# A change to a kernel

A Trainium2 kernel in raw Bass. Each change is traced through the code before it is run; then its result is given, and at the end why.

## The inputs

From the reference program:

~~~python
D_MODEL = 1024
BATCH = 1
SEQ = 256
DEPTH = 1
CHUNK = 64
Q_BLOCK = 128
HEAD_DIM = 64
D_MIX = D_MODEL
SB_HEADS = 8
SB_WIDTH = SB_HEADS * HEAD_DIM
RW_WIDTH = D_MIX - SB_WIDTH
RW_HEADS = RW_WIDTH // HEAD_DIM
DECAY_LORA = 64
AAA_LORA = 64
GATE_LORA = 128
RW_PROJ = 3 * RW_WIDTH + DECAY_LORA + AAA_LORA + GATE_LORA
PROJ_WIDTH = 3 * SB_WIDTH + RW_PROJ
D_FF = 2816
FFN_HALF = 0.5
RMS_EPS = 1e-6
LNX_EPS = 64e-5
GRID_W = 64
CTX_LEN = 256
A_HEADS = 8
A_KV_HEADS = 2
A_GROUPS = A_HEADS // A_KV_HEADS
B_HEADS = 8
B_KV_HEADS = 2
B_GROUPS = B_HEADS // B_KV_HEADS
WINDOW = 128
BLOCK = 128
ROPE_THETA = 10000.0
CONV_WIDTH = 3
LN_EPS = 1e-5
QK_EPS = 1e-6
N_MOD = 6
DEEPNORM_ALPHA = (2.0 * DEPTH) ** 0.25
DEEPNORM_BETA = (8.0 * DEPTH) ** -0.25
OFF_QA = 0
OFF_KA = OFF_QA + A_HEADS * HEAD_DIM
OFF_VA = OFF_KA + A_KV_HEADS * HEAD_DIM
OFF_QB = OFF_VA + A_KV_HEADS * HEAD_DIM
OFF_KB = OFF_QB + B_HEADS * HEAD_DIM
OFF_VB = OFF_KB + B_KV_HEADS * HEAD_DIM
def setup_inputs(seed=0):
    out = dict(first_inputs(seed))
    for name, value in second_inputs(seed + 1).items():
        if name != "x":
            out[name + "_2"] = value
    return out
def setup_inputs(seed=0):
    import zlib
    import numpy as np
    out = dict(_drawn_inputs(seed))
    spreads = {}
    factors = {'sb_q_norm': 4.313,
     'sb_k_norm': 4.529,
     'rw_w2': 6.397,
     'rw_a0': 4.218,
     'rw_k_k': 5.569,
     'rw_k_a': 3.489,
     'rw_ln_w': 4.018,
     'rw_ln_b': 8.0,
     'norm_ffn2': 3.541,
     'ctx_2': 8.0,
     'c_ctx_2': 5.106,
     'b_mod_2': 6.092,
     'b_in_2': 8.0,
     'attn_sink_2': 8.0,
     'q_norm_g_2': 8.0,
     'k_norm_g_2': 8.0,
     'w_branch_b_2': 3.617,
     'ln1_b_2': 2.872,
     'conv_b_2': 8.0,
     'ln2_b_2': 2.851}
    for name, (base, spread) in spreads.items():
        noise = np.random.default_rng([zlib.crc32(name.encode()), seed]).standard_normal(out[name].shape)
        drawn = base * np.exp(spread * noise) if base else spread * noise
        out[name] = jnp.asarray(drawn.astype(out[name].dtype))
    for name, factor in factors.items():
        out[name] = (out[name] * factor).astype(out[name].dtype)
    return out
~~~

## The kernel

This version passes the check below. Parts that the changes do not touch are left out, as marked.

~~~python
from contextlib import ExitStack
import concourse.bass as bass
from concourse import mybir
F32 = mybir.dt.float32
F32R = mybir.dt.float32r
BF16 = mybir.dt.bfloat16
ALU = mybir.AluOpType
ACT = mybir.ActivationFunctionType
ds = bass.ds
P = 128
SEQ = 256
TB = SEQ // P
D = 1024
KT = D // P
HALF = D // 2
D_FF = 2816
PAIRS = D_FF // (2 * P)
# ... lines 18 to 24 stand in the diff
B_OUT1 = B_MOD + N_MOD
B_CTX = B_OUT1 + N_OUT
B_FFN2 = B_CTX + N_CTX
B_WIN2 = B_FFN2 + N_FFN
B_BRANCH = B_WIN2 + N_WIN2
# ... lines 30 to 35 stand in the diff
N_SPLIT = N_SLABS - N_MOD
RMS_EPS = 1e-6
# ... lines 38 to 40 left out
DEEPNORM_ALPHA = 2.0 ** 0.25
HEAD = 64
# ... lines 43 to 49 stand in the diff
                  ("w0", 4), ("a0", 4), ("kk", 4), ("ka", 4), ("rk", 4), ("lnw", 4), ("lnb", 4),
                  ("c", 2 * KT), ("bmod", 48), ("b2", 26), ("qg", 1), ("kg", 1), ("conv", 16 * (PAIRS + 1))):
    V[_name] = _at
    _at += _n
N_VEC = _at
C_ALL = {"ident": (0, 128), "ones": (128, 128), "heads": (256, 64), "spread": (320, 512)}
N_ALL = 832
C_MIX = {"mask2": (0, 256), "lower": (256, 128), "same16": (384, 128), "only32": (512, 128), "only64": (640, 128),
         "suffix": (768, 128), "minus": (896, 128), "sbmask": (1024, 384), "sbneg": (1408, 384),
         "block": (1792, 128), "mean": (1920, 128), "chunk": (2048, 256)}
N_MIX = 2304
# ... lines 61 to 67 stand in the diff
            return where.enter_context(nc.sbuf_tensor(name, shape, dt))
        def sem(name):
            return stack.enter_context(nc.semaphore(name))
        stage = sb("stage", [P, RING, SLAB])
        X = sb("x_res", [P, TB, D])
        HF = sb("h_full", [P, KT, SEQ])
        VEC = sb("vec", [P, N_VEC])
        CA = sb("c_all_sb", [P, N_ALL])
        ZERO = sb("zero", [P, 512], BF16)
        MODV = sb("mod_v", [P, 48, 2])
        SC = sb("silu_c", [P, KT, 2])
        BN = sb("bn", [P, TB, 2, 6])
        SM = sb("small", [P, 128])
        EPS = sb("eps", [P, 4])
        MODP = sb("mod_p", [P, 48, 2])
        ident = CA[:, 0:128]
        ones = CA[:, 128:256]
        def spread(j):
            return CA[0:16, 320 + j * 128:448 + j * 128]
        def heads(j):
            return CA[:, 256 + 16 * j:272 + 16 * j]
        w_mix = ExitStack()
        ANV = sb("anv", [P, TB, 8, 128], where=w_mix)
        BTOK = sb("b_tok", [P, TB, 512], where=w_mix)
        KTOK = sb("k_tok", [P, TB, 512], where=w_mix)
        VTOK = sb("v_tok", [P, TB, 512], where=w_mix)
        NR = sb("n_r", [P, 16, 256], where=w_mix)
        MB = sb("m_b", [P, 16, 256], where=w_mix)
# ... lines 96 to 127 left out
        T = [[sb(f"t{lane}_{n}", [P, 4, 128], where=a_mix) for n in range(7)] for lane in range(2)]
# ... lines 129 to 132 left out
        CM = sb("c_mix_sb", [P, N_MIX], where=a_mix)
        LORA = sb("lora", [P, 2, 512], where=a_mix)
        ET = sb("e_t", [P, 2, 4, HEAD], where=a_mix)
        ST = sb("s_t", [P, 3, 4, HEAD], where=a_mix)
        DL = sb("d_l", [P, 4, 4], where=a_mix)
        KA1 = sb("k_a1", [P, 4], where=a_mix)
        RN = sb("r_n", [16, 2, SEQ], where=a_mix)
        a_mix.close()
        a_att = ExitStack()
        KALL = sb("k_all", [P, 2, 2 * SEQ], where=a_att)
        VALL = sb("v_all", [P, 4, 256], where=a_att)
        ROW = sb("row", [P, 2 * D], where=a_att)
        ROWS = sb("row_small", [P, 264], where=a_att)
        GB = sb("gate_b", [P, 2, D], where=a_att)
        CT = sb("c_att_sb", [P, N_ATT], where=a_att)
        ffn = ExitStack()
        XS = sb("x_s", [P, TB, D], where=ffn)
        SG = sb("s_g", [P, 2, 2, SEQ], where=ffn)
# ... lines 151 to 158 stand in the diff
        DG = sb("d_g", [P, 2, 4, 128], where=ffn)
        ffn.close()
        att = ExitStack()
        GT = sb("gate_t", [P, 16, SEQ], where=att)
        QR = sb("q_raw", [P, 10, SEQ], where=att)
        att2 = ExitStack()
# ... lines 165 to 180 left out
        PS = stack.enter_context(nc.psum_tensor("psum", [P, 8, 512], F32))
        stage_ready = [sem(f"stage_ready{n}") for n in range(RING)]
        stage_free = [sem(f"stage_free{n}") for n in range(RING)]
# ... lines 184 to 187 left out
        hidden_done = sem("hidden_done")
        hid_hi = sem("hid_hi")
# ... lines 190 to 205 left out
        mix_loaded = sem("mix_loaded")
# ... lines 207 to 218 left out
        gate_copied = sem("gate_copied")
# ... lines 220 to 230 left out
        o_ready = sem("o_ready")
        o_copied = sem("o_copied")
# ... lines 233 to 239 stand in the diff
        y_step = sem("y_step")
        cat_ready = sem("cat_ready")
# ... lines 242 to 247 stand in the diff
        gate_diag = sem("gate_diag")
        gate_rows = sem("gate_rows")
# ... lines 250 to 284 left out
        def mixc(name):
            a, n = C_MIX[name]
            return CM[:, a:a + n]
        def vcol(name, j=0):
            return VEC[:, V[name] + j:V[name] + j + 1]
        def over(ap, n, at=1):
            return ap.unsqueeze(at).broadcast_to([P, n, ap.shape[1]] if at == 1 else [P, ap.shape[1], n])
# ... lines 292 to 294 left out
        def _(sp):
            sp.dma_start(X[:, :, :], x.rearrange("t p n -> p t n")).then_inc(x_loaded, 16)
            sp.dma_start(VEC[:, :], vecs).then_inc(vec_loaded, 16)
            sp.dma_start(CA[:, :], c_all).then_inc(vec_loaded, 16)
            for i in range(RING):
                sp.dma_start(stage[:, i, :], slabs[i, :, :]).then_inc(stage_ready[i], 16)
            sp.dma_start(CM[:, :], c_mix).then_inc(mix_loaded, 16)
            sp.dma_start(LORA[:, :, :], lora).then_inc(mix_loaded, 16)
# ... lines 303 to 308 left out
            for s in range(full * RING, N_SLABS):
                sp.wait_ge(stage_free[s % RING], full)
                sp.dma_start(stage[:, s % RING, :], slabs[s, :, :]).then_inc(stage_ready[s % RING], 16)
            sp.wait_ge(x_new, 20)
            sp.dma_start(out.rearrange("t p n -> p t n"), X[:, :, :]).then_inc(out_done, 16)
            sp.wait_ge(out_done, 16)
# ... lines 315 to 340 stand in the diff
                    if par:
                        pool.wait_ge(hidden_done, LEAD + i * 2 + 2 * PAIRS)
                    else:
                        pool.wait_ge(hidden_done, LEAD + i * 2 + (2 * PAIRS - 1))
                    pool.tensor_copy(CW[:, par, :], VEC[:, ds(i * 32 + (V["conv"] + 16 * par), 16)]).then_inc(taps_ready, 1)
        @block.tensor
        def _(pe):
            def mm(out_ap, lhs, rhs, start):
                return pe.matmul(out_ap, lhs, rhs, start=start, stop=True, skip_group_check=True)
# ... lines 350 to 384 left out
            def ffn_products(q, turn, b):
# ... lines 386 to 389 left out
                with pe.Fori(0, PAIRS // 2) as i:
                    for par in range(1, 3):
                        p = i * 2 + par
                        pe.wait_ge(hidden_done, LEAD + i * 2 + (PAIRS * q + par - 1))
                        gate_up(b - 1, p, par % 2)
                        pe.wait_ge(hid_lo, i * 2 + (PAIRS * q + par))
                        pe.wait_ge(lo_ready, i * 6 + (b + 3 * par + 2))
                        down(slot_of(b + 1), 1 - par % 2)
                pe.wait_ge(hid_lo, PAIRS * q + PAIRS)
# ... lines 399 to 401 left out
            pe.wait_ge(vec_loaded, 32)
# ... lines 403 to 409 stand in the diff
                pe.wait_ge(lo_ready, S_WIN + s + 1)
# ... lines 411 to 455 left out
            for s in (11, 12):
                pe.wait_ge(lo_ready, S_WIN + s + 1)
                slot = slot_of(S_WIN + s)
                for k in range(4):
                    for t in range(TB):
                        a = 4 * (s - 11) + k
                        ins = three(PS[:, 2 + t, :], WHI[:, slot, k * 512:k * 512 + 512],
# ... lines 463 to 470 stand in the diff
                        for k in range(KT):
                            a = k * 256 + c * P
# ... lines 473 to 482 stand in the diff
            for src in ("a", "b", "k", "v"):
                for blk in range(TB):
                    if turned >= 2:
                        pe.wait_ge(tok_copied, turned - 1)
                    for j in range(4):
                        f = {"a": AR[:, 2 * j + blk, 0, :], "b": BH[:, j, blk * P:(blk + 1) * P],
                             "k": KH[:, j, blk * P:(blk + 1) * P], "v": U[:, 10 + j, blk * P:(blk + 1) * P]}[src]
                        ins = pe.transpose(PS[:, turned % 2, j * P:(j + 1) * P], f, ident)
# ... lines 491 to 493 left out
            for m in range(2):
                pe.wait_ge(qk_square, m + 1)
# ... lines 496 to 509 stand in the diff
                if g:
                    pe.wait_ge(e_masked, g)
                for hh in range(4):
                    h = 4 * g + hh
                    pb = 64 * (h % 2)
                    q, k = U[pb:pb + 64, 14 + h // 2, :], U[pb:pb + 64, 18 + h // 2, :]
# ... lines 516 to 523 stand in the diff
                    mm(PS[:, hh, 128:256], mixc("minus"), LT[:, hh, 256:384], False)
                    ins = mm(PS[:, hh, 256:384], mixc("suffix"), LT[:, hh, 256:384], False)
                ins.then_inc(e_ready, 1)
                pe.wait_ge(att_ready, g + 1)
                for hh in range(4):
                    h = 4 * g + hh
                    pb = 64 * (h % 2)
                    o = (hh // 2) * 256
                    mm(PS[pb:pb + 64, 4 + g, o:o + 256], SBV[:, 0, h * 64:h * 64 + 64], LT[:, hh, 0:256], True)
# ... lines 533 to 543 stand in the diff
                ins = mm(PS[:, 2 + j // 2, o:o + 256], spread(j), RN[:, 0, :], True)
            ins.then_inc(head_spread, 1)
            pe.wait_ge(cat_ready, 1)
            def unit_stage(n, lane, half):
                blk, g = half, lane
                b0, b1, b2 = 3 * lane, 3 * lane + 1, 3 * lane + 2
                t = T[lane]
                hs = unit_heads(g)
                first = 12 * half
                def four(bank, lhs, rhs, width=128):
# ... lines 554 to 566 stand in the diff
                def a_r(h):
                    pb = 64 * (h % 2)
                    return AR[pb:pb + 64, 2 * (h // 2) + blk, :, :].rearrange("p c n -> p (c n)")
                if n == 1:
                    wait(0, 0)
# ... lines 572 to 574 left out
                    for i in range(4):
                        if i == 2 and lane:
                            pe.wait_ge(u_vec[0], VECS * half + 1)
                        o = (i % 2) * 128
                        to = PS[:, b2, o:o + 128] if i < 2 else PS[:, 6, 256 * lane + o:256 * lane + o + 128]
                        ins = mm(to, a_r(hs[i])[:, 0:128], feat(BH, hs[i]), True)
                elif n == 2:
                    wait(vec=2)
                    for i in range(4):
# ... lines 584 to 596 stand in the diff
                elif n == 5:
                    wait(act=4, vec=5)
                    four(b0, lambda i: t[2][:, i, :], lambda i: t[6][:, i, :])
                    ins = four(b1, lambda i: t[1][:, i, :], lambda i: t[2][:, i, :])
                elif n == 6:
                    wait(act=5, vec=6)
# ... lines 603 to 609 stand in the diff
                elif n in (8, 10):
                    wait(act=6 if n == 8 else 7, vec=8 if n == 8 else 10)
                    ins = four(b2, lambda i: t[1][:, i, :], lambda i: t[2][:, i, :])
                elif n == 11:
                    wait(vec=11)
                    ins = four(b0, lambda i: t[6][:, i, :], lambda i: ANV[:, blk, hs[i], :])
                else:
                    wait(act=8)
# ... lines 618 to 629 left out
                ins.then_inc(u_pe[lane], 1)
            for half in range(2):
# ... lines 632 to 639 stand in the diff
            for c in range(3):
                blk, rs = c // 2, 64 * (c % 2)
# ... lines 642 to 654 left out
            for h in range(8):
                pb, j = 64 * (h % 2), h // 2
                g, i = h // 4, unit_heads(h // 4).index(h)
                for blk in range(TB):
                    o = (j % 2) * 256 + blk * P
                    at = 8 * blk + 4 * g + i
# ... lines 661 to 679 left out
            def out_products(s0, hi, lo):
                for i in range(4):
                    pe.wait_ge(lo_ready, s0 + i + 1)
                    slot = slot_of(s0 + i)
# ... lines 684 to 704 left out
            def values(s, bank, hi, lo):
                pe.wait_ge(lo_ready, s + 1)
                slot = slot_of(s)
# ... lines 708 to 739 left out
            mm(PS[0:16, 3, :], heads(0), TR[:, 0:2, :].rearrange("p a n -> p (a n)"), True).then_inc(head_sum, 1)
# ... lines 741 to 808 left out
            for half in range(2):
                for br in range(2):
# ... lines 811 to 813 left out
                    slot = slot_of(s)
# ... lines 815 to 827 left out
        def _(act):
            n_step = [0]
            def step(ins):
                n_step[0] += 1
                ins.then_inc(act_step, 1)
            def own():
                act.wait_ge(act_step, n_step[0])
            def high(base, p=0):
                slot = slot_of(base)
                act.wait_ge(stage_ready[slot], p * 16 + 16 * ((base + shift(base)) // RING + 1))
                if not (isinstance(p, int) and base + 3 * p < RING):
                    act.wait_ge(slabs_used, p * 3 + (base - RING + 1))
                act.activation(WHI[:, slot, :], stage[:, slot, :], ACT.Copy).then_inc(hi_ready, 1)
            def norm_sums(n, ready):
# ... lines 842 to 845 left out
                act.activation(SM[:, 2:4], SM[:, 0:2], ACT.Sqrt, scale=1.0 / D, bias=EPS[:, 0:1]).then_inc(root, 1)
# ... lines 847 to 851 left out
            def ffn_act(q, b, tail):
                def pair(p, par, i, first=False, ahead=2):
# ... lines 854 to 857 left out
                    act.wait_ge(slabs_used, six * 3 + (b + 3 * par + (2 if first else 1)))
                    act.wait_ge(hidden_done, LEAD + k + max(PAIRS * q + par - 1, 0))
# ... lines 860 to 863 left out
                    else:
                        act.wait_ge(taps_ready, k + (par + 1))
                        for a in range(4):
                            src = PS[:, bank + a % 2, (a // 2) * 256:(a // 2) * 256 + 256]
# ... lines 868 to 876 left out
                    act.wait_ge(hidden_done, LEAD + k + (PAIRS * q + par + 1))
                    if not first:
                        act.wait_ge(slabs_used, six * 3 + (b + 3 * par - 1))
                    act.activation(DHI[:, par % 2, :, :], HID[:, par % 2, :, :], ACT.Copy).then_inc(hid_hi, 1)
# ... lines 881 to 891 left out
            act.activation(SC[:, :, :].rearrange("p k n -> p (k n)"), VEC[:, V["c"]:V["c"] + 16], ACT.Silu)\
               .then_inc(hid_hi, LEAD)
            act.wait_ge(x_loaded, 16)
            act.wait_ge(eps_ready, 1)
            norm_sums(0, lambda t: None)
            for s in range(3):
# ... lines 898 to 903 stand in the diff
            def copy_u(s):
                act.wait_ge(slabs_used, S_WIN + s + 1)
                act.activation(U[:, 2 * s:2 * s + 2, :].rearrange("p a n -> p (a n)"), PS[:, s % 2, :], ACT.Copy)\
                   .then_inc(u_copied, 1)
            for s in range(11):
# ... lines 909 to 936 left out
                if s == 9:
                    act.wait_ge(feature, 2)
                    act.wait_ge(lora_done, 2)
                    act.activation(U[:, 6:10, :].rearrange("p a n -> p (a n)"),
                                   PS[:, 6:8, :].rearrange("p a n -> p (a n)"), ACT.Copy).then_inc(gate_copied, 1)
# ... lines 942 to 945 left out
            act.wait_ge(slabs_used, S_WIN + N_WIN)
            act.activation(SBV[:, :, :], PS[:, 2:4, :], ACT.Copy).then_inc(sbv_ready, 1)
            for n in range(8):
                blk = n % 2
                act.wait_ge(tok_turned, n + 1)
                to = [ANV[:, blk, :, 0:64], BTOK[:, blk, :], KTOK[:, blk, :], VTOK[:, blk, :]][n // 2]
                src = PS[:, n % 2, :]
                if n < 2:
                    src = src.rearrange("p (h c) -> p h c", h=8)
                act.activation(to, src, ACT.Copy).then_inc(tok_copied, 1)
# ... lines 956 to 959 left out
            for g in range(2):
# ... lines 961 to 967 left out
                act.activation(ZT[:, :, :], ZT[:, :, :], ACT.Ln, bias=ones[:, 0:1]).then_inc(ln_ready, 1)
# ... lines 969 to 979 left out
            def copies(n, lane, half):
# ... lines 981 to 984 left out
                if todo:
                    act.wait_ge(u_pe[lane], 12 * half + n)
                for to, bank in todo:
                    if to == "nv":
                        for par in range(2):
                            src = PS[:, bank, par * 128:par * 128 + 128].rearrange("p (a n) -> p a n", a=2)
                            ins = act.activation(ANV[:, blk, 4 * g + par:4 * g + par + 3:2, 64:128], src, ACT.Copy)
                        ins.then_inc(u_act[lane], 1)
                    elif to == "au":
                        for par in range(2):
                            src = PS[:, bank, par * 256:par * 256 + 256].rearrange("p (a n) -> p a n", a=2)
# ... lines 996 to 1009 left out
            act.activation(YS[:, :, :].rearrange("p a n -> p (a n)"), PS[:, 4:6, :].rearrange("p a n -> p (a n)"),
                           ACT.Copy).then_inc(y_step, 1)
# ... lines 1012 to 1019 left out
            act.activation(HHI[:, :, :], HF[:, :, :], ACT.Copy).then_inc(cat_hi, 1)
            high(S_OUT1 + 3)
            act.dma_start(CX[:, :, :], ctx_t).then_inc(att_loaded, 16)
            act.dma_start(CT[:, :], c_att).then_inc(att_loaded, 16)
            act.dma_start(ROWS[:, :], rows[0:1, 4 * D:N_ROW].broadcast_to([P, 264])).then_inc(att_loaded, 16)
            act.dma_start(ROW[:, :], rows[0:1, 0:2 * D].broadcast_to([P, 2 * D])).then_inc(row_loaded, 16)
            for half in range(2):
                part = slice(4 * half, 4 * half + 4)
                act.wait_ge(ctx_full, half + 1)
                act.activation(CHI[:, part, :], CX[:, part, :], ACT.Copy).then_inc(ctx_hi, 1)
# ... lines 1030 to 1081 left out
            def exps(i):
# ... lines 1083 to 1085 left out
                for par in range(2):
                    at = 2 * i + par
                    act.activation(PM[:, i % 2, par, :], PS[:, 2 * (i % 2) + par, :], ACT.Exp, scale=SCALE,
                                   bias=SM[:, 32 + at:33 + at], accum_out=SM[:, 64 + at:65 + at]).then_inc(p_ready, 1)
            def copy_pt(i):
# ... lines 1091 to 1093 left out
                act.activation(PT[:, i % 2, 0, :], PS[:, 4, :], ACT.Copy).then_inc(pt_act, 1)
# ... lines 1095 to 1103 left out
            for half in range(2):
                act.wait_ge(merged, half + 1)
                part = slice(4 * half, 4 * half + 4)
                act.activation(MHI[:, part, :], MF[:, part, :], ACT.Copy).then_inc(m_hi, 1)
# ... lines 1108 to 1119 left out
            act.dma_start(ROW[:, :], rows[0:1, 2 * D:4 * D].broadcast_to([P, 2 * D])).then_inc(row_loaded, 16)
# ... lines 1121 to 1125 left out
        def _(vec):
            n_step = [0]
            def step(ins):
                n_step[0] += 1
                ins.then_inc(vec_step, 1)
            def own():
                vec.wait_ge(vec_step, n_step[0])
            def low(base, p=0):
                slot = slot_of(base)
# ... lines 1135 to 1138 left out
                vec.sem_inc(stage_free[slot], 1)
# ... lines 1140 to 1146 left out
            def h_scale(turn, mul, add=None):
# ... lines 1148 to 1153 left out
                for half in range(2):
                    vec.wait_ge(h_hi, 2 * turn + half + 1)
                    part = slice(4 * half, 4 * half + 4)
                    vec.tensor_tensor(HLO[:, part, :], HF[:, part, :], HHI[:, part, :].bitcast(F32), ALU.subtract)\
                       .then_inc(h_lo, 1)
            def add_half(s, half=0.5):
                vec.wait_ge(slabs_used, s)
                for t in range(TB):
                    for n in range(2):
                        part = X[:, t, n * HALF:(n + 1) * HALF]
                        vec.scalar_tensor_tensor(part, PS[:, 2 * t + n, :], half, part, ALU.mult, ALU.add)\
                           .then_inc(x_new, 1)
            def ffn_vec(q, b, tail):
                def pair(par, i, first=False, ahead=2):
# ... lines 1168 to 1170 left out
                    if q == 2:
                        vec.wait_ge(center, k + (par + 1))
                        bank = 4 + 2 * (par % 2)
                        for m in range(2):
                            if m:
                                vec.wait_ge(tap_before, k + (par + 1))
                            for a in range(4):
                                src = PS[:, bank + a % 2, (a // 2) * 256:(a // 2) * 256 + 256]
                                c = CG[:, par % 2, a, :]
                                src, c = (src[:, 1:256], c[:, 0:255]) if m else (src[:, 0:255], c[:, 1:256])
# ... lines 1181 to 1185 left out
                    vec.wait_ge(silu_done, k + (PAIRS * q + par + 1))
                    vec.wait_ge(hid_hi, LEAD + k + max(PAIRS * q + par - 1, 0))
                    bank = 4 + 2 * (par % 2)
                    up = PS[:, bank:bank + 2, 256:512] if q < 2 else CG[:, par % 2, 2:4, :]
                    vec.tensor_tensor(HID[:, par % 2, :, :], SG[:, par % 2, :, :], up, ALU.mult).then_inc(hidden_done, 1)
                    if ahead and q < 2:
                        low(b + 3 * par + 3, k)
                    vec.wait_ge(hid_hi, LEAD + k + (PAIRS * q + par + 1))
# ... lines 1194 to 1204 left out
            vec.memset(EPS[:, 0:1], RMS_EPS).then_inc(hidden_done, LEAD)
# ... lines 1206 to 1289 left out
            for g in range(2):
# ... lines 1291 to 1293 left out
                vec.tensor_tensor(LT[:, :, :], LT[:, :, :], over(mixc("sbmask"), 4), ALU.mult).then_inc(l_ready, 1)
                vec.wait_ge(e_ready, g + 1)
                vec.tensor_tensor(ZT[:, :, :], PS[:, 0:4, 0:384], over(mixc("sbneg"), 4), ALU.min).then_inc(e_masked, 1)
# ... lines 1297 to 1304 left out
            def shares(n, lane, half):
                b0, b1, b2 = 3 * lane, 3 * lane + 1, 3 * lane + 2
                t, blk, g = T[lane], half, lane
                at = 8 * half + 4 * lane
                def tiles(bank):
                    return PS[:, bank, :].rearrange("p (a n) -> p a n", a=4)
                def double(bank):
                    return PS[:, bank:bank + 2, :].rearrange("p b (a n) -> p (b a) n", a=2)
# ... lines 1313 to 1318 stand in the diff
                    two = over(mixc("lower"), 2)
                    vec.tensor_tensor(t[0][:, 0:2, :], tiles(b2)[:, 0:2, :], two, ALU.mult)
                    done(vec.tensor_tensor(t[0][:, 2:4, :], tiles(6)[:, 2 * lane:2 * lane + 2, :], two, ALU.mult))
# ... lines 1322 to 1332 stand in the diff
                    r = AR[:, 4 * g + blk:4 * g + blk + 3:2, 1, :]
                    done(vec.tensor_tensor(RT[:, 2 * g:2 * g + 2, blk * P:(blk + 1) * P],
                                           PS[:, b1, 0:256].rearrange("p (a n) -> p a n", a=2), r, ALU.add))
            for half in range(2):
# ... lines 1337 to 1347 stand in the diff
                decay = DL[:, :, c:c + 1].broadcast_to([P, 4, HEAD])
                if c:
                    through = PS[:, 0, 0:256].rearrange("p (a n) -> p a n", a=4)
                    step(vec.tensor_tensor(ST[:, c, :, :], through, ST[:, c - 1, :, :], ALU.add))
                    own()
                    step(vec.tensor_tensor(ST[:, c, :, :], src, ST[:, c, :, :], ALU.add))
                    own()
                    src = ST[:, c, :, :]
                vec.tensor_tensor(ST[:, c, :, :], src, decay, ALU.mult).then_inc(s_ready, 1)
# ... lines 1357 to 1368 left out
            for j in range(4):
                ins = vec.scalar_tensor_tensor(HF[:, 4 + j, :], YC[:, j, :], vcol("lnb", j), U[:, 6 + j, :],
                                               ALU.add, ALU.mult)
            ins.then_inc(cat_ready, 1)
            low(S_OUT1 + 1)
            vec.wait_ge(cat_hi, 1)
            vec.tensor_tensor(HLO[:, :, :], HF[:, :, :], HHI[:, :, :].bitcast(F32), ALU.subtract).then_inc(cat_lo, 1)
# ... lines 1376 to 1382 stand in the diff
                                            ALU.mult, ALU.add)
                ins.then_inc(ctx_full, 1)
            for r in range(4):
# ... lines 1386 to 1391 left out
                if r == 1:
                    for half in range(2):
                        part = slice(4 * half, 4 * half + 4)
# ... lines 1395 to 1440 left out
            for n in range(2):
                src, to = (QR[:, 0, :], KALL[:, 0, 0:256]) if n == 0 else (KALL[:, 1, 0:256], KALL[:, 1, 0:256])
# ... lines 1443 to 1445 left out
                vec.tensor_tensor(to, to, TK[:, n, :], ALU.add).then_inc(roped, 1)
# ... lines 1447 to 1461 left out
            def maxima(i):
# ... lines 1463 to 1470 left out
                at = 2 * i
                step(vec.tensor_reduce(SM[:, at % 16:at % 16 + 2], ps, mybir.AxisListType.X, ALU.max))
                own()
                to, mx = SM[:, 32 + at:34 + at], SM[:, at % 16:at % 16 + 2]
                if br == 0:
                    vec.scalar_tensor_tensor(to, mx, -SCALE, NS[:, j:j + 5:4], ALU.mult, ALU.min).then_inc(max_done, 1)
                else:
                    vec.tensor_scalar(to, mx, -SCALE, None, ALU.mult).then_inc(max_done, 1)
            def scale_o(n):
                br, t = n // 2, n % 2
                vec.wait_ge(pv_done, 4 * n + 4)
                at = 64 + 8 * n
# ... lines 1483 to 1487 left out
                vec.tensor_tensor(OT[:, t, br * 512:br * 512 + 512].rearrange("p (h c) -> p h c", h=8),
                                  PS[:, 6 + t, :].rearrange("p (h c) -> p h c", h=8),
                                  SM[:, at:at + 8].unsqueeze(2).broadcast_to([P, 8, 64]), ALU.mult).then_inc(o_scaled, 1)
# ... lines 1491 to 1512 left out
            for half in range(2):
                vec.wait_ge(slabs_used, S_BRANCH + 2 * half + 2)
                part = slice(4 * half, 4 * half + 4)
# ... lines 1516 to 1521 left out
                vec.tensor_tensor(flat(MF[:, part, :]), flat(MF[:, part, :]), flat(MT), ALU.add).then_inc(merged, 1)
# ... lines 1523 to 1529 left out
            def layer_norm(n, used):
# ... lines 1531 to 1544 left out
                for t in range(TB):
# ... lines 1546 to 1553 left out
                    for h in range(2):
                        part = slice(h * HALF, (h + 1) * HALF)
# ... lines 1556 to 1567 left out
def constants():
    import numpy as np
    i, j = np.arange(P)[:, None], np.arange(P)[None, :]
    heads = np.zeros((P, 4, 16))
# ... lines 1572 to 1576 left out
    c_all = place([np.eye(P), np.ones((P, P)), heads, spread], N_ALL)
    same = lambda n: i // n == j // n
    on = np.ones((P, P))
    strict = i < j
    c_mix = place([
# ... lines 1582 to 1593 left out
    where = np.arange(P) % HEAD
# ... lines 1595 to 1602 left out
    c_att = place([np.cos(angle), np.sin(angle), rot,
# ... lines 1604 to 1606 left out
def layout(i):
    import numpy as np
    f = {k: np.asarray(v, np.float32) for k, v in i.items()}
    def by_columns(w, width=256):
        kt, n = w.shape[0] // P, w.shape[1] // width
        return w.reshape(kt, P, n, width).transpose(2, 1, 0, 3).reshape(n, P, kt * width)
    def by_rows(w):
        per = SLAB // w.shape[1]
        return w.reshape(-1, per, P, w.shape[1]).transpose(0, 2, 1, 3).reshape(-1, P, SLAB)
    def ffn(gate, up, down):
        g, u, d = by_columns(gate), by_columns(up), by_rows(down)
        order = [g[0], u[0]]
# ... lines 1619 to 1622 left out
    sb, rw = w[:, :1536], w[:, 1536:]
    win = np.concatenate([rw[:, 1536:1664], rw[:, 1664:1792], rw[:, 512:1024], rw[:, 0:512], rw[:, 1024:1536],
                          sb[:, 0:1024]], axis=1)
    w2 = f["w_in_2"][0]
    by_head = np.concatenate([np.arange(h * HEAD, (h + 1) * HEAD) for h in HEAD_ORDER])
    qa, ka, va = w2[:, 0:512][:, by_head], w2[:, 512:640], w2[:, 640:768]
# ... lines 1629 to 1637 stand in the diff
             + list(by_columns(np.concatenate([qa, qb, w2[:, 1536:]], axis=1)))
             + [ba[0], bb[0], ba[1], bb[1]] + list(by_rows(f["w_out_2"][0]))
             + ffn(f["w_up_2"][0][:, :D_FF], f["w_up_2"][0][:, D_FF:], f["w_down_2"][0]))
    slabs = np.stack(slabs)
    def cols(v):
        return v.reshape(-1, P).T
# ... lines 1644 to 1653 left out
    vecs = np.concatenate([
        cols(f["norm_ffn1"][0]), cols(f["norm_mix"][0]), cols(f["norm_ffn2"][0]), twice(f["sb_q_norm"][0]),
        twice(f["sb_k_norm"][0]), cols(f["sb_out_norm"][0]), cols(mu), cols(f["rw_w0"][0]), cols(f["rw_a0"][0]),
        cols(f["rw_k_k"][0]), cols(f["rw_k_a"][0]), cols(f["rw_r_k"][0].reshape(-1)), cols(f["rw_ln_w"][0]),
        cols(f["rw_ln_b"][0]), c2, cols(f["b_mod_2"][0]), cols(b2), twice(f["q_norm_g_2"][0]),
        twice(f["k_norm_g_2"][0]), taps], axis=1)
    c_all, c_mix, c_att = constants()
    lora = np.stack([np.concatenate([f["rw_w2"][0], f["rw_a2"][0]]), f["rw_g2"][0]], axis=1)
    b_in = f["b_in_2"][0]
# ... lines 1663 to 1669 stand in the diff
def kernel(**inputs):
    import numpy as np
# ... lines 1672 to 1674 left out
    arrays = {f"in_{k}": np.ascontiguousarray(v) for k, v in layout(inputs).items()}
# ... lines 1676 to 1681 left out
~~~

## The check

Each version is built for the chip and then run in the instruction-level simulator with its race detector on. The run must end, and the outputs must be finite and agree with the reference within bounds. A version can fail by a data race, a semaphore race, a deadlock, NaN or inf, wrong values, a read of memory that it has not written, or a refusal by the build. The simulator fills memory that was never written with NaN and refuses most reads of bytes that still belong to an earlier tile.

## Change 1, to the kernel above

~~~diff
--- before.py
+++ after.py
@@ -18,7 +18,7 @@
 SLAB = 2048
 RING = 3
 N_FFN = 3 * PAIRS
-N_WIN, N_MOD, N_OUT, N_CTX, N_WIN2, N_BRANCH = 13, 24, 4, 2, 14, 4
+N_WIN, N_MOD, N_OUT, N_CTX, N_WIN2, N_BRANCH = 13, 9, 4, 2, 14, 4
 B_FFN1 = 0
 B_WIN = B_FFN1 + N_FFN
 B_MOD = B_WIN + N_WIN
@@ -30,6 +30,7 @@
 B_OUT2 = B_BRANCH + N_BRANCH
 B_FFN3 = B_OUT2 + N_OUT
 N_SLABS = B_FFN3 + N_FFN
+N_SIDE = 6 * D // 256 - N_MOD
 S_FFN1, S_WIN = B_FFN1, B_WIN
 S_OUT1, S_CTX, S_FFN2, S_WIN2, S_BRANCH, S_OUT2, S_FFN3 = (
     b - N_MOD for b in (B_OUT1, B_CTX, B_FFN2, B_WIN2, B_BRANCH, B_OUT2, B_FFN3))
@@ -43,7 +44,9 @@
 SCALE = HEAD ** -0.5
 NEG = -1.0e30
 LEAD = 1
-ACTS, VECS, POOLS = 9, 12, 5
+ACTS, VECS, PARTS = 9, 12, 5
+POOL_STEPS = 2 * KT - 1
+MOD_TILES = 2 * N_MOD
 V = {}
 _at = 0
 for _name, _n in (("g1", KT), ("g2", KT), ("g3", KT), ("sbq", 1), ("sbk", 1), ("sbo", 4), ("mu", 14),
@@ -61,7 +64,7 @@
 C_ATT = {"cos": (0, 256), "sin": (256, 256), "rot": (512, 128), "band": (640, 256)}
 N_ATT = 896
 N_ROW = 4 * D + 256 + 8
-def build_block(nc, slabs, x, ctx_t, vecs, c_all, c_mix, c_att, lora, rows, out):
+def build_block(nc, slabs, mods, x, ctx_t, vecs, c_all, c_mix, c_att, lora, rows, out):
     stack = ExitStack()
     with stack:
         def sb(name, shape, dt=F32, where=stack):
@@ -151,8 +154,13 @@
         HID = sb("hid", [P, 2, 2, SEQ], where=ffn)
         DHI = sb("d_hi", [P, 2, 2, SEQ], F32R, where=ffn)
         DLO = sb("d_lo", [P, 2, 2, SEQ], F32R, where=ffn)
+        CW = sb("c_w", [P, 2, 16], where=ffn)
+        side_set = ExitStack()
+        MST = sb("mod_stage", [P, RING, SLAB], where=side_set)
+        ACC = sb("mod_acc", [P, N_SIDE * 256], where=side_set)
+        MT1 = sb("mod_product", [P, 256], where=side_set)
+        side_set.close()
         CG = sb("c_g", [P, 2, 4, SEQ], where=ffn)
-        CW = sb("c_w", [P, 2, 16], where=ffn)
         CX = sb("ctx_f", [P, KT, SEQ], where=ffn)
         CHI = sb("ctx_hi", [P, KT, SEQ], F32R, where=ffn)
         CLO = sb("ctx_lo", [P, KT, SEQ], F32R, where=ffn)
@@ -233,7 +241,7 @@
         u_pe = [sem(f"unit_products{n}") for n in range(2)]
         u_act = [sem(f"unit_act{n}") for n in range(2)]
         u_vec = [sem(f"unit_vec{n}") for n in range(2)]
-        u_pool = [sem(f"unit_pool{n}") for n in range(2)]
+        u_part = [sem(f"unit_part{n}") for n in range(2)]
         s_products = sem("state_products")
         s_ready = sem("state_ready")
         y_products = sem("y_products")
@@ -242,6 +250,9 @@
         cat_hi = sem("cat_hi")
         cat_lo = sem("cat_lo")
         mod_done = sem("mod_done")
+        mod_copied = sem("mod_copied")
+        side_loaded = [sem(f"side_loaded{n}") for n in range(RING)]
+        side_step = sem("side_step")
         mod_ready = sem("mod_ready")
         att_loaded = sem("att_loaded")
         row_loaded = sem("row_loaded")
@@ -315,26 +326,33 @@
         @block.gpsimd
         def _(pool):
             pool.memset(ZERO[:, :], 0.0).then_inc(zero_ready, 1)
-            for half in range(2):
-                for n in (2, 5):
-                    for lane in range(2):
-                        t = T[lane]
-                        at = 8 * half + 4 * lane
-                        def part(to, src, mask, op=ALU.mult):
-                            pool.tensor_tensor(to[:, :, :], src, over(mask, 4), op).then_inc(u_pool[lane], 1)
-                        if n == 2:
-                            pool.wait_ge(u_vec[lane], VECS * half + 3)
-                            if half:
-                                pool.wait_ge(u_pe[lane], 12 * half)
-                            part(t[2], t[0][:, :, :], mixc("same16"))
-                            part(t[1], MB[:, at:at + 4, 0:128], mixc("same16"))
-                            pool.wait_ge(u_pool[lane], POOLS * half + 2)
-                            part(t[5], t[1][:, :, :], ident, ALU.add)
-                        else:
-                            pool.wait_ge(u_pe[lane], 12 * half + 4)
-                            part(t[4], t[0][:, :, :], mixc("only32"))
-                            pool.wait_ge(u_pool[lane], POOLS * half + 4)
-                            part(t[0], t[0][:, :, :], mixc("only64"))
+            def load(slot, n):
+                pool.dma_start(MST[:, slot, :], mods[ds(n, 1), :, :].rearrange("a p n -> (a p) n"))\
+                    .then_inc(side_loaded[slot], 16)
+            def side(slot, i, acc):
+                done = i * (RING * POOL_STEPS) + slot * POOL_STEPS
+                pool.wait_ge(side_loaded[slot], i * 16 + 16)
+                for k in range(KT):
+                    w = MST[:, slot, k * 256:k * 256 + 256]
+                    by = SC[:, k, 0:1].broadcast_to([P, 256])
+                    if k == 0:
+                        pool.tensor_tensor(acc, w, by, ALU.mult).then_inc(side_step, 1)
+                    else:
+                        pool.wait_ge(side_step, done + (2 * k - 1))
+                        pool.tensor_tensor(MT1[:, :], w, by, ALU.mult).then_inc(side_step, 1)
+                        pool.wait_ge(side_step, done + 2 * k)
+                        pool.tensor_tensor(acc, acc, MT1[:, :], ALU.add).then_inc(side_step, 1)
+                pool.wait_ge(side_step, done + POOL_STEPS)
+            for slot in range(RING):
+                load(slot, slot)
+            pool.wait_ge(hid_hi, LEAD)
+            with pool.Fori(0, N_SIDE // RING - 1) as i:
+                for slot in range(RING):
+                    side(slot, i, ACC[:, ds(i * (RING * 256) + slot * 256, 256)])
+                    load(slot, i * RING + (slot + RING))
+            for slot in range(RING):
+                n = N_SIDE - RING + slot
+                side(slot, N_SIDE // RING - 1, ACC[:, n * 256:n * 256 + 256])
             pool.wait_ge(x_new, 16)
             with pool.Fori(0, 6) as i:
                 for par in range(2):
@@ -403,7 +421,13 @@
             pe.wait_ge(xs_ready, 2)
             turn_x(XS)
             ffn_products(0, 0, S_FFN1)
+            pe.wait_ge(side_step, N_SIDE * POOL_STEPS)
+            pe.wait_ge(hidden_done, LEAD + PAIRS)
+            for n in range(2 * N_SIDE):
+                ins = mm(PS[:, 7, n:n + 1], ACC[:, n * P:(n + 1) * P], ones[:, 0:1], True)
+            ins.then_inc(mod_done, 1)
             pe.wait_ge(xs_ready, 4)
+            pe.wait_ge(mod_copied, 1)
             turn_x(XS)
             pe.wait_ge(h_lo, 4)
             def win_slab(s):
@@ -463,8 +487,8 @@
                                     WLO[:, slot, k * 512:k * 512 + 512], HHI[:, a, t * P:(t + 1) * P],
                                     HLO[:, a, t * P:(t + 1) * P], a == 0, swap=True)
                 ins.then_inc(slabs_used, 1)
-            def mod_part(m):
-                for i in range(3 * m, 3 * m + 3):
+            def mod_slabs(first, n):
+                for i in range(first, first + n):
                     slot = (B_MOD + i) % RING
                     pe.wait_ge(stage_ready[slot], 16 * ((B_MOD + i) // RING + 1))
                     for c in range(2):
@@ -473,10 +497,6 @@
                             ins = mm(PS[:, 7, (2 * i + c) * 2:(2 * i + c) * 2 + 2], stage[:, slot, a:a + P],
                                      SC[:, k, :], k == 0)
                     ins.then_inc(stage_free[slot], 1)
-                if m == 7:
-                    mm(PS[0:16, 6, 0:2], heads(0), SC[:, 0, :], True).then_inc(mod_done, 1)
-            pe.wait_ge(gate_copied, 1)
-            mod_part(0)
             turned = 0
             pe.wait_ge(feature, 4)
             pe.wait_ge(u_copied, 11)
@@ -496,14 +516,14 @@
                 for j in range(4):
                     ins = sum_heads(j, (SQ2 if m == 0 else OS)[:, j, :], PS[0:16, 2, m * 256:m * 256 + 256])
             ins.then_inc(head_sum, 1)
-            mod_part(1)
+            pe.wait_ge(gate_copied, 1)
+            mod_slabs(0, 1)
             pe.wait_ge(head_rn, 2)
             for m in range(2):
                 for j in range(4):
                     o = (j % 2) * 256
                     ins = mm(PS[:, 3 + 2 * m + j // 2, o:o + 256], spread(j), RN[:, m, :], True)
                 ins.then_inc(head_spread, 1)
-            mod_part(2)
             for g in range(2):
                 pe.wait_ge(qk_ready, 2)
                 pe.wait_ge(tok_copied, 8)
@@ -516,8 +536,7 @@
                     mm(PS[:, hh, 0:256], k[:, 0:128], q, True)
                     ins = mm(PS[:, hh, 256:384], k[:, 128:256], q[:, 128:256], False)
                 ins.then_inc(z_ready, 1)
-                if g == 0:
-                    mod_part(3)
+                mod_slabs(1 + 3 * g, 3)
                 pe.wait_ge(l_ready, g + 1)
                 for hh in range(4):
                     mm(PS[:, hh, 0:256], mixc("suffix"), LT[:, hh, 0:256], False)
@@ -533,11 +552,12 @@
                     ins = mm(PS[pb:pb + 64, 4 + g, o + 128:o + 256], SBV[:, 1, h * 64:h * 64 + 64],
                              LT[:, hh, 256:384], False)
                 ins.then_inc(o_ready, 1)
-            mod_part(4)
             pe.wait_ge(o_copied, 2)
             for j in range(4):
                 ins = sum_heads(j, SQ2[:, j, :], PS[0:16, 6, 0:256])
             ins.then_inc(head_sum, 1)
+            mod_slabs(7, 2)
+            mm(PS[0:16, 7, 64:66], heads(0), SC[:, 0, :], True).then_inc(mod_done, 1)
             pe.wait_ge(head_rn, 3)
             for j in range(4):
                 o = (j % 2) * 256
@@ -554,13 +574,13 @@
                     for i in range(4):
                         ins = mm(PS[:, bank, i * width:(i + 1) * width], lhs(i), rhs(i), True)
                     return ins
-                def wait(act=0, vec=0, pool=0):
+                def wait(act=0, vec=0, part=0):
                     if act or half:
                         pe.wait_ge(u_act[lane], act + ACTS * half)
                     if vec or half:
                         pe.wait_ge(u_vec[lane], vec + VECS * half)
-                    if pool:
-                        pe.wait_ge(u_pool[lane], pool + POOLS * half)
+                    if part:
+                        pe.wait_ge(u_part[lane], part + PARTS * half)
                 def feat(ap, h):
                     pb = 64 * (h % 2)
                     return ap[pb:pb + 64, h // 2, blk * P:(blk + 1) * P]
@@ -584,13 +604,13 @@
                         o = (i % 2) * 256
                         ins = mm(PS[:, b0 + i // 2, o:o + 256], feat(BH, hs[i]), a_r(hs[i]), True)
                 elif n == 3:
-                    wait(vec=3, pool=3)
+                    wait(vec=3, part=2)
                     four(b0, lambda i: t[2][:, i, :], lambda i: t[1][:, i, :])
                     four(b1, lambda i: t[1][:, i, :], lambda i: t[2][:, i, :])
                     ins = four(b2, lambda i: NR[:, 8 * half + 4 * lane + i, 0:128],
                                lambda i: VTOK[:, blk, hs[i] * 64:hs[i] * 64 + 64], 64)
                 elif n == 4:
-                    wait(act=2, vec=4)
+                    wait(act=2, vec=4, part=3)
                     four(b0, lambda i: t[4][:, i, :], lambda i: t[5][:, i, :])
                     four(b1, lambda i: t[4][:, i, :], lambda i: t[3][:, i, :])
                     ins = four(b2, lambda i: t[3][:, i, :], lambda i: t[4][:, i, :])
@@ -603,7 +623,7 @@
                     ins = four(b2, lambda i: t[3][:, i, :], lambda i: t[5][:, i, :])
                 elif n in (7, 9):
                     src, low = (t[6], t[4]) if n == 7 else (t[5], t[0])
-                    wait(vec=7 if n == 7 else 9, pool=5)
+                    wait(vec=7 if n == 7 else 9, part=5)
                     for i in range(4):
                         pe.transpose(PS[:, b0, i * P:(i + 1) * P], src[:, i, :], ident)
                     ins = four(b1, lambda i: low[:, i, :], lambda i: src[:, i, :])
@@ -632,8 +652,6 @@
                 for n in range(1, 13):
                     for lane in range(2):
                         unit_stage(n, lane, half)
-                    if half == 0 and n in (4, 8, 12):
-                        mod_part(5 + n // 4 - 1)
             for lane in range(2):
                 pe.wait_ge(u_act[lane], 2 * ACTS)
                 pe.wait_ge(u_vec[lane], 2 * VECS)
@@ -898,6 +916,8 @@
                 high(s)
             h_high(0)
             ffn_act(0, S_FFN1, True)
+            act.wait_ge(mod_done, 1)
+            act.activation(MODV[:, MOD_TILES:48, 0], PS[:, 7, 0:2 * N_SIDE], ACT.Copy).then_inc(mod_copied, 1)
             norm_sums(1, lambda t: act.wait_ge(x_new, 2 * t + 2))
             h_high(1)
             high(S_WIN + 2)
@@ -1313,6 +1333,8 @@
                 if n in (1, 2, 3, 4, 5, 6, 7, 8, 9, 10, 12):
                     vec.wait_ge(u_pe[lane], 12 * half + n)
                 done = lambda ins: ins.then_inc(u_vec[lane], 1)
+                def part(to, src, mask, op=ALU.mult):
+                    vec.tensor_tensor(to[:, :, :], src, over(mask, 4), op).then_inc(u_part[lane], 1)
                 if n == 1:
                     if half:
                         vec.wait_ge(u_pe[lane], 12)
@@ -1322,11 +1344,20 @@
                     done(vec.tensor_tensor(NR[:, at:at + 4, :], double(b0), over(mixc("mask2"), 4), ALU.mult))
                 elif n == 2:
                     done(vec.tensor_tensor(MB[:, at:at + 4, :], double(b0), over(mixc("mask2"), 4), ALU.mult))
+                    vec.wait_ge(u_vec[lane], VECS * half + 3)
+                    part(t[2], t[0][:, :, :], mixc("same16"))
+                    part(t[1], MB[:, at:at + 4, 0:128], mixc("same16"))
+                    vec.wait_ge(u_part[lane], PARTS * half + 2)
+                    part(t[5], t[1][:, :, :], ident, ALU.add)
                 elif n == 3:
                     done(vec.tensor_copy(t[4][:, :, :], tiles(b1)))
                 elif n in (4, 5, 6, 8, 10):
                     to, old, bank = {4: (6, 5, b0), 5: (5, 6, b0), 6: (6, 5, b2), 8: (5, 6, b2), 10: (6, 5, b2)}[n]
                     done(vec.tensor_tensor(t[to][:, :, :], t[old][:, :, :], tiles(bank), ALU.add))
+                    if n == 5:
+                        part(t[4], t[0][:, :, :], mixc("only32"))
+                        vec.wait_ge(u_part[lane], PARTS * half + 4)
+                        part(t[0], t[0][:, :, :], mixc("only64"))
                 elif n in (7, 9):
                     done(vec.tensor_copy(t[2][:, :, :], tiles(b1)))
                 elif n == 12:
@@ -1337,11 +1368,16 @@
                 for n in range(1, 13):
                     for lane in range(2):
                         shares(n, lane, half)
-            vec.wait_ge(mod_done, 1)
-            step(vec.tensor_tensor(MODV[:, :, :], PS[:, 7, 0:96].rearrange("p (a n) -> p a n", n=2),
-                                   over(VEC[:, V["bmod"]:V["bmod"] + 48], 2, 2), ALU.add))
+            vec.wait_ge(mod_done, 2)
+            vec.wait_ge(mod_copied, 1)
+            step(vec.tensor_tensor(MODV[:, 0:MOD_TILES, :], PS[:, 7, 0:2 * MOD_TILES].rearrange("p (a n) -> p a n", n=2),
+                                   over(VEC[:, V["bmod"]:V["bmod"] + MOD_TILES], 2, 2), ALU.add))
+            step(vec.tensor_tensor(MODV[:, MOD_TILES:48, 0], MODV[:, MOD_TILES:48, 0],
+                                   VEC[:, V["bmod"] + MOD_TILES:V["bmod"] + 48], ALU.add))
             own()
-            vec.tensor_scalar(MODP[:, :, :], MODV[:, :, :], 1.0, None, ALU.add).then_inc(mod_ready, 1)
+            vec.tensor_scalar(MODP[:, 0:MOD_TILES, :], MODV[:, 0:MOD_TILES, :], 1.0, None, ALU.add).then_inc(mod_ready, 1)
+            vec.tensor_scalar(MODP[:, MOD_TILES:48, 0], MODV[:, MOD_TILES:48, 0], 1.0, None, ALU.add)\
+               .then_inc(mod_ready, 1)
             for c in range(3):
                 vec.wait_ge(s_products, c + 1)
                 src = PS[:, 3, 0:256].rearrange("p (a n) -> p a n", a=4)
@@ -1376,7 +1412,7 @@
             low(S_OUT1 + 2)
             low(S_OUT1 + 3)
             vec.wait_ge(att_loaded, 48)
-            vec.wait_ge(mod_ready, 1)
+            vec.wait_ge(mod_ready, 2)
             for half in range(2):
                 for k in range(4 * half, 4 * half + 4):
                     ins = vec.tensor_scalar(CX[:, k, :], CX[:, k, :], MODP[:, 8 + k, 1:2], MODV[:, k, 1:2],
@@ -1629,9 +1665,10 @@
     qb, kb, vb = w2[:, 768:1280][:, by_head], w2[:, 1280:1408], w2[:, 1408:1536]
     keys, values = np.concatenate([ka, kb], axis=1), np.concatenate([va, vb], axis=1)
     ba, bb = by_columns(f["w_branch_a_2"][0][by_head], 512), by_columns(f["w_branch_b_2"][0][by_head], 512)
+    mod = by_columns(f["w_mod_2"][0])
     slabs = (ffn(f["ffn1_gate"][0], f["ffn1_up"][0], f["ffn1_down"][0])
              + list(by_columns(win)) + list(by_rows(sb[:, 1024:1536]))
-             + list(by_columns(f["w_mod_2"][0])) + list(by_rows(f["w_out"][0]))
+             + list(mod[:N_MOD]) + list(by_rows(f["w_out"][0]))
              + list(by_columns(keys)) + list(by_columns(values))
              + ffn(f["ffn2_gate"][0], f["ffn2_up"][0], f["ffn2_down"][0])
              + list(by_columns(keys)) + list(by_columns(values))
@@ -1663,7 +1700,7 @@
     rows = np.concatenate([f["ln1_g_2"][0], f["ln1_b_2"][0], f["ln2_g_2"][0], f["ln2_b_2"][0],
                            b_in[640:768], b_in[1408:1536], f["attn_sink_2"][0]]).reshape(1, N_ROW)
     return {
-        "slabs": slabs, "x": f["x"][0].reshape(TB, P, D),
+        "slabs": slabs, "mods": np.ascontiguousarray(mod[N_MOD:]), "x": f["x"][0].reshape(TB, P, D),
         "ctx_t": f["ctx_2"][0].T.reshape(KT, P, SEQ).transpose(1, 0, 2),
         "vecs": vecs, "c_all": c_all, "c_mix": c_mix, "c_att": c_att, "lora": lora, "rows": rows,
     }
~~~

### Trace

1. The diff in order.
- Constants: `N_MOD` goes from 24 to 9, and `N_SIDE` = 24 - 9 = 15. `POOL_STEPS` = 15, `MOD_TILES` = 18, and `POOLS` becomes `PARTS` = 5.
- SBUF: `CW` moves ahead. `side_set` (`MST`, `ACC`, `MT1`) is allocated and closed, and `CG` onward reuse its bytes.
- Semaphores: `u_part`, `mod_copied`, `side_loaded[3]` and `side_step` are new.
- Pool: the unit shares go. DMA loads of `mods` and multiply-adds come in.
- PE: 30 one-column products into bank 7 after FFN1, `mod_part` becomes `mod_slabs`, and the wait on `gate_copied` moves.
- ACT: a copy of bank 7 to `MODV[:, 18:48, 0]`.
- Vector: takes the five shares per unit, and the bias adds are split.
- Layout: adds `mods`.

2. Pool counting. Per side, k=0 gives one step and k=1..7 give two each, so 15. The waits for k=1 are done+1 and done+2, for k=7 done+13 and done+14, and at the end done+15. `MT1` is rewritten at k=2 only after done+3, when its reader is done. `done` is i*45+slot*15: 0, 15, 30 first, 90 at i=2 slot 0, and 180, 195, 210 last. The total is 225 = `N_SIDE * POOL_STEPS`.

3. Pool loads. Each slot gets 1 + 4 loads. The wait is `i * 16 + 16`, 16 first and 80 last, with only one load in flight per slot. The reload follows `pool.wait_ge(side_step, done + POOL_STEPS)`, so no slot is overwritten under a reader. Indices run from 3 to 3*3+5 = 14, inside 15. `SC` is ordered by `pool.wait_ge(hid_hi, LEAD)`, since the Silu is the first incrementer.

4. Is the product right? `by_columns` gives w[k*128+p, col]. The sum over k is in `ACC`, and the `ones` product sums partitions. Tile n lands in column n, and `MODV` 18+n is slab 9+n//2. Values agree. The context path reads column 1 only at `8 + k` ≤ 15 and `k` ≤ 7, below 18.

5. Bank 7 after FFN1. `pe.wait_ge(hidden_done, LEAD + PAIRS)` means that pair 9, the last in banks 6 and 7, has been read by the multiply. ACT copies after `mod_done` 1. PE waits for `mod_copied` before `turn_x`, so the second increment of `mod_done` cannot meet ACT's wait. No cycle: Pool needs only loads and `SC`.

6. Main-ring slabs. Calls cover 0; 1..3; 4..6; 7, 8, which is nine. `B_MOD` = 46, and 9 and 24 are both multiples of 3, so later slots keep their numbers. `N_SLABS` falls from 164 to 149, both 2 mod 3. Bank 7 holds columns 0..35 plus the marker at 64:66. `start` clears bits rather than data (the Trainium skill, PSUM), so the marker harms nothing. Between the old and new places of `gate_copied`, the printed products write banks 0, 1 and 2, whereas the gate copy reads 6 and 7.

7. Vector shares. At n=1 two increments, at n=2 the third, and then the wait for `VECS * half + 3`. Parts 1 and 2 write `t[2]` and `t[1]`, a wait for 2 follows, and part 3 writes `t[5]`. PE n=3 needs 2, and n=4 needs 3. The vector's own read of `t[5]` at n=4 follows `u_pe` 4, which carries that wait. At n=5 `t[4]` is rewritten after `u_pe` 5, past PE's n=4 reads. `t[0]` is masked in place after part 4, and PE 7 and 9 wait for 5. In half 1 the vector has waited for `u_pe` 14 before its n=2 parts. All tensors start at partition 0. Ordered.

8. `MODV` adds. The vector waits for `mod_done` 2 and `mod_copied` 1, then `own()` covers both steps, and two increments make `mod_ready` 2, as the printed reader expects. Other readers, if any, stand in left-out lines.

9. The reused bytes. Who else owns the memory under `side_set` during FFN1? `a_mix.close()` stands directly before `a_att`, so both begin at one base, taking stack order. `a_att` holds 4096+4096+8192+1056+8192+3584 = 29216 bytes. `XS`, `SG`, `HID`, `DHI`, `DLO` and `CW` add 8192+4*4096+128 = 24704. `MST` therefore starts at offset 53920 and ends at 78496; `ACC` ends at 93856 and `MT1` at 94880.

10. `CM` lies in `a_mix` and is loaded by `sp.dma_start(CM[:, :], c_mix)` at the start, with no printed wait. Where is it? `T` alone puts 2*7*2048 = 28672 bytes before it. The passing kernel loads it while FFN1 uses `XS` to `DLO`, offsets 29216 to 53792, so its 9216 bytes must lie past 53792. Behind it come `LORA` 4096, `ET` 2048, `ST` 3072, `DL` 64, `KA1` 16 and `RN` 2048, or 11344.

11. Upper bound. The printed permanent buffers take 24576+8192+8192+1424+3328+1024+384+64+96+512+16+384 = 48192. `WHI` and `WLO` with three slots of 2048 words take 49152, and `HHI` and `HLO` 16384, all needed in FFN1; their declarations are left out. If they lie below the base, it is at least 113728. The Trainium skill on SBUF leaves about 208 KiB = 212992 usable, so `a_mix` ends by 99264 and `CM` starts by 78704. To clear `MT1`, `CM` would have to start at 94880.

12. So `CM` falls between 53792 and 87920, within `MST` and `ACC`. Does anything order the two? Pool's first loads wait for nothing, and its `ACC` writes wait only for `side_loaded`, `hid_hi` and Pool's own `side_step`. SP's load signals `mix_loaded`, on which Pool never waits. The old occupants, `CG` and `CX`, came into use after the mixing; these arrive while `CM` must hold its masks. Exact offsets of lines 96 to 132 are left out, so this rests on the bound.

13. Weighing. Counts, banks, slots and the moved shares all close. The open fault is the early reuse: two unordered DMA or Pool writes against SP's load of `CM` (and probably `LORA`), which the race detector would meet at the very start, before wrong masks could show in values. It fails to hold only if the unseen layout puts those constants outside `side_set`. The forecast is a data race.

Verdict before the run: it fails with a data race (chance of passing: 40 in 100).

### Result

The version failed with a data race.

~~~text
RaceCondition: Single-core race (core 0)
WRITE(c_mix_sb) without proper synchronization with prior op WRITE(mod_stage) that updates side_loaded2 to 16, but this WRITE only waited on side_loaded2 >= 0. Both are SDMA packets (numbered per (queue, engine) ring, over the whole run, in the order their producers registered them): prior is packets on SWDGE queue 0 (qPoolDynamic) engines 0,1,2,3,4,5,6,7,8,9,10,11,12,13,14,15 (#2 on engine 0); current is packets on HWDGE queue of SP (qSPDynamicHW) engines 0,1,2,3,4,5,6,7,8,9,10,11,12,13,14,15 (#6 on engine 0): different DMA queues, and nothing but a waited semaphore orders packets across queu [cut]
Prior Instruction I-103 :  PL DMACopy out=[dt.float32@mod_stage_set+4096:[[6144, 128], [1, 2048]]] in=[dt.float32@in_mods_set+524288:[[2048, 128], [1, 2048]]] queue=qPoolDynamic mode=Copy oob_is_err=True cce_op=AluOpType.bypass single_packet=False ant_dge_precooked=False  update:S[side_loaded2]+=16
Current Instruction I-58 :  SP DMACopy out=[dt.float32@c_mix_sb_set:[[2304, 128], [1, 2304]]] in=[dt.float32@in_c_mix_set:[[2304, 128], [1, 2304]]] queue=qSPDynamicHW mode=Copy oob_is_err=True cce_op=AluOpType.bypass single_packet=False ant_dge_precooked=True  update:S[mix_loaded]+=16
~~~

## Trying a fix

Step 12 found this: SP's unguarded load of `CM` (I-58) meets Pool's load of `mods` into slot 2 of `MST` (I-103, `side_loaded2` to 16). The repair must issue `CM`, and likely `LORA`, after the `ACC` reads, which `mod_done` marks. SP cannot stall there, since FFN1 needs its slabs.

~~~diff
--- before.py
+++ after.py
@@ -310,6 +310,4 @@
             for i in range(RING):
                 sp.dma_start(stage[:, i, :], slabs[i, :, :]).then_inc(stage_ready[i], 16)
-            sp.dma_start(CM[:, :], c_mix).then_inc(mix_loaded, 16)
-            sp.dma_start(LORA[:, :, :], lora).then_inc(mix_loaded, 16)
             full = N_SLABS // RING
             with sp.Fori(1, full) as i:
@@ -918,4 +916,6 @@
             ffn_act(0, S_FFN1, True)
             act.wait_ge(mod_done, 1)
+            act.dma_start(CM[:, :], c_mix).then_inc(mix_loaded, 16)
+            act.dma_start(LORA[:, :, :], lora).then_inc(mix_loaded, 16)
             act.activation(MODV[:, MOD_TILES:48, 0], PS[:, 7, 0:2 * N_SIDE], ACT.Copy).then_inc(mod_copied, 1)
             norm_sums(1, lambda t: act.wait_ge(x_new, 2 * t + 2))
~~~

PE raises `mod_done` after its reads of `ACC` and after `side_step` 225, which follows every load and product of Pool. Both constant loads now come behind that, and `mix_loaded` still reaches 32. No space is added. The risks lie in left-out lines: a wait on `mix_loaded` before FFN1 ends would deadlock, and an early write of `KA1` or another `a_mix` tensor could race with `ACC`. Passing is more likely than not. Chance of passing: 70 in 100.

The patched version passed the check.

The pass confirms that loading `CM` and `LORA` from ACT behind `mod_done` 1 leaves no reported race, and that no left-out line needs them earlier. It cures the fault and keeps the side products on Pool. "The repair must issue `CM` ... after the `ACC` reads" is too strong: the message shows overlap with `mod_stage` only, and separate bytes would also do. Moving `LORA` was a guess, marked "likely". The simulator pass settles nothing about the chip.

## Why change 1 failed

Buffers of closed stacks can share bytes, and what keeps tenants of the same bytes apart is order alone. Before the change no printed early writer used these bytes beside SP's constant loads: `CG` and `CX` come into use after the mixing. The message says that only a waited semaphore orders packets across queues.

A chip would be harmed as well: the Trainium skill on DMA gives a waited completion semaphore as the ordering that a kernel author has between two DMAs, and none is waited on here, so either masks or modulation weights can be overwritten. Not run on a chip.

The trace in hindsight. The forecast was right, and steps 9 to 12 decided it by bounding where `CM` lies against `MST`. The message names slot 2 of `MST`, one of Pool's unwaited first loads, as step 12 said.

Recounted: 29216, 24704, 53920, 78496, 93856, 94880, 225 side steps, 48192 and 11344 all hold.

Step 11 rested on left-out declarations and on the guess that they lie below the base. The overlap of `CM` with `mod_stage` is now settled. Whether `ACC` shares bytes with `CM` or `LORA` is not: the message does not name `ACC`. The patched version leaves every buffer in its place and puts both constant loads after the reads of `ACC`, so its pass does not settle that either.

To carry over. When a new buffer is placed in an SBUF region that closed stacks share, and is filled by an early DMA that waits for nothing, add up its byte range and check every other tenant that is loaded early, constants included.
